# A change to a kernel

A Trainium2 kernel in raw Bass. Each change is traced through the code before it is run; then its result is given, and at the end why.

## The inputs

From the reference program:

~~~python
D_MODEL = 1024
BATCH = 1
SEQ = 256
DEPTH = 1
CHUNK = 64
EPS = 1e-6
GLA_HEADS = 4
GLA_DK = D_MODEL // 2
GLA_DV = D_MODEL
GLA_HK = GLA_DK // GLA_HEADS
GLA_HV = GLA_DV // GLA_HEADS
GLA_GATE_RANK = 16
GLA_GATE_NORMALIZER = 16.0
SSM_EXPAND = 2
SSM_DINNER = SSM_EXPAND * D_MODEL
SSM_HEADDIM = 64
SSM_HEADS = SSM_DINNER // SSM_HEADDIM
SSM_GROUPS = 8
SSM_HPG = SSM_HEADS // SSM_GROUPS
SSM_DSTATE = 128
SSM_CONV = 4
SSM_CONV_DIM = SSM_DINNER + 2 * SSM_GROUPS * SSM_DSTATE
MOE_GROUPS = 4
MOE_EPG = 8
MOE_EXPERTS = MOE_GROUPS * MOE_EPG
MOE_TOPK = 2
MOE_DFF = 256
N_BRANCH = 2
N_MOD = 6
IN_SIZES = (GLA_DK, GLA_DK, GLA_DV, GLA_DV, GLA_GATE_RANK, SSM_DINNER, SSM_CONV_DIM, SSM_HEADS, N_BRANCH * D_MODEL)
D_IN = GLA_DK + GLA_DK + GLA_DV + GLA_DV + GLA_GATE_RANK + SSM_DINNER + SSM_CONV_DIM + SSM_HEADS + N_BRANCH * D_MODEL
kernel_name = 'hybrid_gla_ssd_hmoe_adaln'
~~~

The reference program's inputs, by name, type and shape:

~~~text
x: float32 [1, 256, 1024]
c: float32 [1, 1024]
ada_w: float32 [1, 1024, 6144]
ada_b: float32 [1, 6144]
norm1_g: float32 [1, 1024]
w_in: float32 [1, 1024, 11312]
gla_w_gk2: float32 [1, 16, 512]
gla_b_gk: float32 [1, 512]
gla_norm_g: float32 [1, 256]
conv_w: float32 [1, 4, 4096]
conv_b: float32 [1, 4096]
dt_bias: float32 [1, 32]
a_log: float32 [1, 32]
d_skip: float32 [1, 32]
ssm_norm_g: float32 [1, 2048]
w_oa: float32 [1, 1024, 1024]
w_ob: float32 [1, 2048, 1024]
w_out: float32 [1, 1024, 1024]
norm2_g: float32 [1, 1024]
router_group_w: float32 [1, 1024, 4]
router_group_b: float32 [1, 4]
router_expert_w: float32 [1, 1024, 32]
router_expert_b: float32 [1, 32]
expert_w1: float32 [1, 4, 8, 1024, 256]
expert_w3: float32 [1, 4, 8, 1024, 256]
expert_w2: float32 [1, 4, 8, 256, 1024]
final_norm_g: float32 [1024]
~~~

## The kernel

This version passes the check below. Parts that the changes do not touch are left out, as marked.

~~~python
from contextlib import ExitStack
import concourse.bass as bass
import numpy as np
from concourse import mybir
F32, F32R, I32 = mybir.dt.float32, mybir.dt.float32r, mybir.dt.int32
ALU = mybir.AluOpType
ACT = mybir.ActivationFunctionType
AX_X = mybir.AxisListType.X
P = 128
T = 256
TT = T // P
D = 1024
KD = D // P
CH = 64
# ... lines 15 to 20 left out
E, EG, FF = 32, 8, 256
CW, HC = 512, 256
# ... lines 23 to 28 stand in the diff
for _n, _w in (("q", 512), ("k", 512), ("v", 1024), ("g", 1024), ("gk", RANK), ("z", DI), ("xbc", CONV_CH),
               ("dt", SH), ("gate", 2 * D)):
# ... lines 31 to 46 left out
PIECES = []
# ... lines 48 to 50 left out
PIECE_AT = {p_: i for i, p_ in enumerate(PIECES)}
SPLITS = [p_ for p_ in PIECES if p_[0] != "ada"]
SPLIT_AT = {p_: i for i, p_ in enumerate(SPLITS)}
# ... lines 54 to 86 left out
for _n in PLAN:
    if _n[0] == "unit":
        for _h in range(2):
            _at += 2 if _n[1] == "ob" else 1
            PIECES_OF[_n[1:], _h] = _at
# ... lines 92 to 98 stand in the diff
        rounded = {}
        def sb2(name, *dims):
            with nc.sbuf_tensor(name, [P, *dims], F32) as plain:
                pass
            rounded[name] = ctx.enter_context(nc.sbuf_tensor(name + "_rounded", [P, *dims], F32R))
            return plain
        def sem(name):
            return ctx.enter_context(nc.semaphore(name))
        ring = sb2("ring", SLOTS, KD, HC)
        x_sb = sb2("x_sb", TT, D)
        hT = sb2("hT", KD, T)
# ... lines 110 to 112 left out
        g_sb = sb2("g_sb", TT, D)
        r_z = sb2("r_z", 4096)
        r_xs = sb2("r_xs", 4096)
        r_bt = sb2("r_bt", 2048)
        r_ct = sb2("r_ct", 2048)
        r_btm = sb2("r_btm", 2048)
        r_lm = sb2("r_lm", 4096)
        r_st = sb2("r_st", 4096)
        r_pv = sb2("r_pv", 3, 512)
        def view(region, pattern, **kw):
            return region[:].rearrange(pattern, **kw)
# ... lines 124 to 157 left out
        gt2b = view(r_q, "p d -> p d")
        s2b, sh2b = r_ct[:, 0:D], r_ct[:, D:2 * D]
        diag = r_pv[:, 0:2, :]
        m_tmp = r_pv[:, 2, :]
# ... lines 162 to 181 stand in the diff
        gkT, wgk2 = r_z[0:RANK + 1, 2688:2688 + T], r_z[0:RANK + 1, 2944:2944 + 512]
        gk_ls = g_sb[:, 1]
# ... lines 184 to 199 left out
        wr, rb, lg, rt, rt4, mask, rank1, ohG, ohx, cnt, jv, jp, ix = (late[k] for k in (
            "wr", "rb", "lg", "rt", "rt4", "mask", "rank1", "ohG", "ohx", "cnt", "jv", "jp", "ix"))
        jt = r_k[:, 0:3 * JOBS * E].rearrange("p (a b) -> p a b", b=E)
# ... lines 203 to 209 stand in the diff
        upto = sb("upto", P)
        after = sb("after", P)
        earlier = sb("earlier", P)
# ... lines 213 to 219 stand in the diff
        cols = sb("cols", NCOL)
        rows = sb("rows", 3, SH)
        cact = sb("cact", KD)
        mod = sb("mod", 48)
        st = sb("st", 16)
# ... lines 225 to 229 left out
        gss = sb("gss", 1, TT, GH)
        sss = sb("sss", 1, TT, SG)
# ... lines 232 to 254 stand in the diff
        s_const = sem("s_const")
        s_pool = sem("s_pool_chain")
        s_dve = sem("s_dve_chain")
        s_act = sem("s_act_chain")
        (x_sq, xn_done, cact_done, sm_done, a_exp, dt_sp, dA_done, ones_done, conv_step, conv_done,
         silu_done, gk_in, gk_l, gk_done, kdec_done, eac_done, rhs_done, L_done, gO_sq, xdd_done, skip_done,
         y_done, y_sq, ob_done, diag_done, x2_sq, x2n_done, rt_in, rt_e, rt_in2, rt_e2, mask_ok,
         x3_sq, fin_done, out_done) = (
            sem(n) for n in (
# ... lines 264 to 270 left out
        def mix_wait(eng, name):
            bank, b, turn = mix(name)
            eng.wait_ge(bank_full[b], turn + 1)
            return bank
# ... lines 275 to 282 left out
        def unit_wait(eng, name, half):
            bank, b, turn = unit(name, half)
            eng.wait_ge(bank_full[b], turn + 1)
            return bank
        def unit_used(name, half):
            return bank_free[unit(name, half)[1]]
        def unit_taken(eng, name, half):
            _, b, turn = unit(name, half)
            eng.wait_ge(bank_free[b], turn + 1)
        def piece_used(eng, p_):
            kind, i, h, r = p_
            if kind == "ada":
                modulated(eng, i, h)
            elif p_ in HALVES:
                eng.wait_ge(half_read, HALVES.index(p_) + 1)
            elif p_ in OB_FIRST:
                eng.wait_ge(ob_read, OB_FIRST.index(p_) + 1)
            else:
                unit_wait(eng, (kind, i), h)
# ... lines 302 to 304 left out
        def low_of(p_):
            return rounded["ring"][:, PIECE_AT[p_] % LOADS]
        def high_of(p_):
            return rounded["ring"][:, LOADS + SPLIT_AT[p_] % HIGHS]
# ... lines 309 to 322 stand in the diff
            return ap.rearrange("p (h q) -> p h q", q=SP_)
        def over(ap, n):
            return ap.unsqueeze(len(ap.shape)).to_broadcast([*ap.shape, n])
        y_rows = nc.dram_tensor("y_rows", [(E + JOBS) * W, D], F32, kind="Internal").ap()
# ... lines 327 to 331 left out
        def modulated(eng, i, h=1):
            eng.wait_ge(ADA_SEM[i], 2 * ADA_TURN[i] + h + 1)
        def modulate(eng, i):
            if i >= 2:
                mix_wait(eng, ("ada", i - 2))
            pieces = [("ada", i, h, 0) for h in range(2)]
# ... lines 338 to 349 left out
            for k in range(KD):
                for h in range(2):
# ... lines 352 to 354 left out
                    else:
                        eng.wait_ge(chain_step[h], dve_steps[h])
# ... lines 357 to 365 left out
        def _(sp):
            rowsA = conv_w[0].rearrange("w (t p) -> (w t) p", p=P)
            sp.dma_start(stackA, rowsA).then_inc(s_stack, 16)
            at = 0
# ... lines 370 to 375 stand in the diff
                sp.dma_start(slot_of(p_), piece_src(p_)).then_inc(slot_full[n % LOADS], 16)
                if p_ == ("ada", 0, 1, 0):
                    sp.dma_start(x_sb[:], x[0].rearrange("(t p) d -> p t d", p=P)).then_inc(s_x, 16)
                if p_ == ("ada", 3, 1, 0):
                    sp.dma_start(wsm, small_w).then_inc(s_small, 16)
# ... lines 381 to 384 left out
                if p_ == ("oa", 1, 1, 0):
                    unit_wait(sp, ("gate", 3), 1)
                    sp.dma_start(x_sb[:], x[0].rearrange("(t p) d -> p t d", p=P)).then_inc(s_x, 16)
                if p_ == ("out", 1, 1, 0):
                    for h in range(2):
                        unit_taken(sp, ("oa", 1), h)
                    sp.dma_start(wr[:, :, 0:4], router_group_w[0].rearrange("(k p) n -> p k n", p=P)).then_inc(s_wr, 16)
# ... lines 392 to 426 stand in the diff
            extra = sp.value_load(jobs_i[0:1, JOBS:JOBS + 1], min_val=0, max_val=JOBS)
            with sp.If(extra > 0):
# ... lines 429 to 441 stand in the diff
                sp.wait_ge(fin_done, t + 1)
                sp.dma_start(out[0, t * P:(t + 1) * P, :], x_sb[:, t]).then_inc(out_done, 16)
            sp.wait_ge(out_done, 16 * TT)
        @block.gpsimd
        def _(pool):
# ... lines 447 to 475 left out
            for i in (1, 4, 5, 6, 7, 8):
                modulate(nc.gpsimd, i)
                if i == 1:
                    link(nc.gpsimd.memset(zeros, 0.0))
                    for i in range(JOBS * W // P):
                        pool.dma_start(y_rows[E * W + i * P:E * W + (i + 1) * P, :], zeros).then_inc(rows_zeroed, 16)
# ... lines 482 to 486 left out
            for j in range(4):
                b = j % 2
                if j == 0:
                    for name in [("gU", NC - 1, 0), ("gU", NC - 1, 1), ("cb", 0), ("cb", 1)]:
                        mix_wait(pool, name)
                if j >= 2:
                    for t in range(TT):
                        mix_wait(pool, ("diag", j - 2, t))
                    mix_wait(pool, ("U", j - 2, 2))
                src = xs[:, :, j * 512:(j + 1) * 512]
                for t in range(TT):
                    h = slice(8 * j, 8 * j + 8)
                    link(nc.gpsimd.tensor_tensor(heads(xdt[:, b, t]), heads(src[:, t]), over(dt[:, t, h], SP_), ALU.mult))
                    nc.gpsimd.tensor_tensor(heads(xdd[:, b, t]), heads(xdt[:, b, t]), over(dend[:, t, h], SP_),
# ... lines 501 to 513 stand in the diff
            pool.wait_ge(moe_done, 1)
# ... lines 515 to 521 left out
        def _(act):
# ... lines 523 to 527 left out
            split = [0]
# ... lines 529 to 538 left out
            for t in range(TT):
                ins = nc.scalar.activation(hT[:].rearrange("p k t -> p (k t)")[:, t * D:(t + 1) * D], x_sb[:, t], ACT.Square,
                                           accum_out=st[:, t:t + 1])
# ... lines 542 to 641 left out
            def ssd_squares(j):
                for t in range(TT):
                    act.wait_ge(y_done, 2 * j + t + 1)
                    for a in range(2):
# ... lines 646 to 650 left out
                        nc.scalar.activation(sq[:], z_tm[:, t, g * 256:(g + 1) * 256], ACT.Square,
                                             accum_out=sss[:, 0, t, g:g + 1]).then_inc(y_sq, 1)
# ... lines 653 to 687 left out
            for i in range(4):
                before((("ob", i // 2), i % 2))
                act.wait_ge(m_full, i + 1)
                nc.scalar.copy(m_parts[0][:, 2 * i:2 * i + 2], mT[:, 2 * i:2 * i + 2]).then_inc(m_hi, 1)
            before(PLAN[-1])
            for i in range(2):
                for t in range(TT):
# ... lines 695 to 697 left out
                    nc.scalar.activation(sq_d[:, 0:CW], x_sb[:, t, i * CW:(i + 1) * CW], ACT.Square,
                                         accum_out=st[:, 2 + 4 * i + t:3 + 4 * i + t]).then_inc(x2_sq, 1)
            for i in range(4):
                before(("x2T", i))
                bank = mix_wait(act, ("x2T", i))
                nc.scalar.copy(hT[:, 4 * (i % 2):4 * (i % 2) + 4, (i // 2) * P:(i // 2 + 1) * P],
                               bank[:].rearrange("p (k t) -> p k t", k=4)).then_inc(mix_used(("x2T", i)), 1)
            for t in range(TT):
                act.wait_ge(x2n_done, t + 1)
                nc.scalar.copy(h2_parts[0][:, t], h2[:, t]).then_inc(h2_hi, 1)
            act.wait_ge(rt_in, 1)
# ... lines 709 to 773 stand in the diff
                with act.Fori(1, extra + 1) as j:
                    act.wait_ge(x_sel, j)
                    for k in range(2):
                        ins = nc.scalar.copy(x_rows[:, 4 * k:4 * k + 4, :], ps[6 + k][:, 0:4 * W].rearrange(
# ... lines 778 to 791 stand in the diff
            def link(ins):
# ... lines 793 to 807 left out
            split = [0]
# ... lines 809 to 1106 left out
            def pick(dst, vals, top, w, tmp):
                link(nc.vector.tensor_tensor(tmp[:, :, 0:w], vals, top.to_broadcast([P, TT, w]), ALU.is_equal))
                link(nc.vector.tensor_tensor(tmp[:, :, 0:w], tmp[:, :, 0:w],
                                             w_down[:, 0:w].unsqueeze(1).to_broadcast([P, TT, w]), ALU.mult))
                link(nc.vector.reduce_max(R[23][:, :, 0:1], tmp[:, :, 0:w], AX_X))
                link(nc.vector.tensor_tensor(dst, tmp[:, :, 0:w], R[23][:, :, 0:1].to_broadcast([P, TT, w]), ALU.is_equal))
# ... lines 1113 to 1135 left out
            nc.vector.tensor_tensor(mask.rearrange("p t (g e) -> p t g e", g=4), over(R[2][:, :, 0:4], EG),
                                    R[19].unsqueeze(2).to_broadcast([P, TT, 4, EG]), ALU.mult).then_inc(mask_ok, 1)
            before("pos")
            bank = mix_wait(dve, "pos")
            dve.wait_ge(mask_ok, 1)
# ... lines 1141 to 1165 stand in the diff
            of_job, tmp_j, tmp_k = (jt[:, i * JOBS:(i + 1) * JOBS] for i in range(3))
            def extra_windows():
                link(nc.vector.tensor_scalar(need, cnt[:, 0], W + 0.5, None, ALU.is_ge))
                for n_w in range(2, T // W):
                    link(nc.vector.scalar_tensor_tensor(need, cnt[:, 0], n_w * W + 0.5, need, ALU.is_ge, ALU.add))
                link(nc.vector.tensor_tensor_scan(upto_e, need, need, 0.0, ALU.add, ALU.bypass))
                link(nc.vector.tensor_tensor(before_e, upto_e, need, ALU.subtract))
                link(nc.vector.tensor_tensor(of_job, wide(before_e), nth, ALU.is_le))
                link(nc.vector.tensor_tensor(tmp_j, wide(upto_e), nth, ALU.is_gt))
                link(nc.vector.tensor_tensor(of_job, of_job, tmp_j, ALU.mult))
                link(nc.vector.tensor_tensor(tmp_j, of_job, wide(count0[:, 0:E]), ALU.mult))
                link(nc.vector.reduce_sum(jv[:, 0], tmp_j, AX_X))
                link(nc.vector.tensor_tensor(tmp_k, of_job, wide(before_e), ALU.mult))
                link(nc.vector.reduce_sum(jv[:, 1], tmp_k, AX_X))
            def ranks_of_extra_windows():
                link(nc.vector.tensor_tensor(jv[:, 2], count1[:, 0:JOBS], jv[:, 1], ALU.subtract))
                for t in range(TT):
                    link(nc.vector.tensor_tensor(tmp_j, of_job, wide(rank1[:, t]), ALU.mult))
                    link(nc.vector.reduce_sum(jv[:, 3], tmp_j, AX_X))
                    link(nc.vector.scalar_tensor_tensor(jp[:, t], jv[:, 2], -float(W), jv[:, 3], ALU.mult, ALU.add))
                nc.vector.tensor_copy(jobs_i[:, 0:JOBS], jv[:, 0])
                nc.vector.tensor_copy(jobs_i[:, JOBS:JOBS + 1], upto_e[:, E - 1:E]).then_inc(jobs_ok, 1)
            def rows_of_outputs():
# ... lines 1189 to 1202 left out
            def row_numbers():
                link(nc.vector.tensor_scalar(ix[:, 3], ix[:, 0], W + 0.5, None, ALU.is_ge))
                link(nc.vector.scalar_tensor_tensor(ix[:, 4], ix[:, 2], float(E - 1), ix[:, 1], ALU.add, ALU.subtract))
                link(nc.vector.tensor_tensor(ix[:, 4], ix[:, 4], ix[:, 3], ALU.mult))
                link(nc.vector.tensor_tensor(ix[:, 4], ix[:, 4], ix[:, 1], ALU.add))
# ... lines 1208 to 1252 stand in the diff
                with dve.Fori(1, extra + 1) as j:
                    dve.wait_ge(x_free, j)
# ... lines 1255 to 1263 stand in the diff
                                                    ALU.mult, ALU.add))
                link(nc.vector.scalar_tensor_tensor(y_two[:, t, 0], y_two[:, t, 0], R[17][:, t, 0:1], gt2b, ALU.mult,
                                                    ALU.mult))
                nc.vector.tensor_tensor(x_sb[:, t], x_sb[:, t], y_two[:, t, 0], ALU.add).then_inc(y_sum, 1)
            dve.wait_ge(s_fng, 16)
            dve.wait_ge(x3_sq, TT)
# ... lines 1270 to 1274 left out
        def _(pe):
# ... lines 1276 to 1282 left out
            def mm(o, l, r, start=True, stop=True):
                return nc.tensor.matmul(o, l, r, start=start, stop=stop)
# ... lines 1285 to 1293 left out
            def split_product(o, l, r, start, stop):
# ... lines 1295 to 1305 left out
            def channel_major(u, src):
                n_r = 2 if u[0] == "ob" else 1
                for half in range(2):
                    bank, done = bank_of(u, half)
# ... lines 1310 to 1320 left out
            def token_major(u, src):
                for half in range(2):
                    w = parts((*u, half, 0))
                    for t in range(TT):
                        bank, done = bank_of(u, t)
# ... lines 1326 to 1531 left out
            ins.then_inc(full("router"), 1)
# ... lines 1533 to 1538 left out
            mm(bank[:, 2 * E:3 * E], ones[:], mask[:, 0], True, False)
            mm(bank[:, 2 * E:3 * E], ones[:], mask[:, 1], False, True).then_inc(full("pos"), 1)
            mix_taken(pe, ("x2T", 3))
# ... lines 1542 to 1629 stand in the diff
def by_partition(w):
    return np.ascontiguousarray(w.reshape(-1, P, w.shape[-1]).transpose(1, 0, 2))
def packed(inputs):
    w_in = inputs["w_in"][0]
    of = {"ada": inputs["ada_w"][0], "oa": inputs["w_oa"][0], "ob": inputs["w_ob"][0], "out": inputs["w_out"][0]}
    pieces = np.empty((len(PIECES), P, KD, HC), np.float32)
    for n, (kind, i, h, r) in enumerate(PIECES):
        w, at = (of[kind], 0) if kind in of else (w_in, OFF[kind])
# ... lines 1638 to 1646 stand in the diff
    nc = bacc.Bacc("TRN2", target_bir_lowering=False, num_devices=1)
    inputs = {name: np.asarray(a) for name, a in inputs.items()}
    laid_out = {name: np.ascontiguousarray(inputs[name]) for name in _INS}
# ... lines 1650 to 1658 left out
~~~

## The check

Each version is built for the chip and then run in the instruction-level simulator with its race detector on. The run must end, and the outputs must be finite and agree with the reference within bounds. A version can fail by a data race, a semaphore race, a deadlock, NaN or inf, wrong values, a read of memory that it has not written, or a refusal by the build. The simulator fills memory that was never written with NaN and refuses most reads of bytes that still belong to an earlier tile.

## Change 1, to the kernel above

~~~diff
--- before.py
+++ after.py
@@ -23,6 +23,7 @@
 SLOTS, LOADS, HIGHS = 8, 5, 3
 AHEAD = 2
 W = 64
+MOE_SLOTS = 16
 JOBS = 2 * T // W
 OFF = {}
 _at = 0
@@ -92,7 +93,7 @@
     PIECES_OF[_n] = _at
 def trunk(nc, x, c, ada_b, norm1_g, gla_w_gk2, gla_b_gk, gla_norm_g, conv_w, conv_b, dt_bias, a_log,
           d_skip, ssm_norm_g, norm2_g, router_group_w, router_group_b, router_expert_w,
-          router_expert_b, final_norm_g, pieces, small_w, w1_packed, w3_packed, w2_packed, out):
+          router_expert_b, final_norm_g, pieces, small_w, expert_pieces, out):
     with ExitStack() as ctx:
         def sb(name, *dims):
             return ctx.enter_context(nc.sbuf_tensor(name, [P, *dims], F32))
@@ -162,20 +163,20 @@
         h2 = view(r_v, "p (t d) -> p t d", t=TT)
         h2_parts = rounded["r_ct"][:].rearrange("p (t d) -> p t d", t=TT), rounded["r_v"][:].rearrange(
             "p (t d) -> p t d", t=TT)
-        two = lambda ap: ap.rearrange("p (b k d) -> p b k d", b=2, k=2)
-        w2_slot, w2_low, w2_high = two(r_z[:]), two(rounded["r_z"][:]), two(rounded["r_xs"][:])
-        w13_high = [v.rearrange("p (k f) -> p k f", k=KD) for v in (
-            rounded["g_sb"][:].rearrange("p t d -> p (t d)"), rounded["r_bt"][:], rounded["r_st"][:, 2048:],
-            rounded["hT"][:].rearrange("p k t -> p (k t)"))]
+        moe_slots = [r_z[:, 0:2048], r_z[:, 2048:4096], view(g_sb, "p t d -> p (t d)"), r_xs[:, 0:2048], r_xs[:, 2048:4096],
+                     r_st[:, 2048:4096]] + [ring[:, i].rearrange("p k n -> p (k n)") for i in (0, 4, 1, 5, 2, 6, 3, 7)] + [
+                     r_bt[:], view(hT, "p k t -> p (k t)")]
+        up_half = lambda s_: moe_slots[s_].rearrange("p (k n) -> p k n", k=KD)
+        down_w = lambda s_: moe_slots[s_].rearrange("p (f d) -> p f d", f=2)
         fng = r_k[:, 0:D]
-        sq_d = g_sb[:, 0]
-        pickS = rounded["r_pv"][:, 0, :].rearrange("p (b t e r) -> p b t e r", b=2, t=TT, e=2)
-        hsel = rounded["r_lm"][:].rearrange("p (b k e l r) -> p b k e l r", b=2, k=KD, e=2, l=2)
+        sq_d = r_lm[:, 0:D]
+        sq_end = r_xs[:, 0:D]
+        pickS = rounded["r_pv"][:, 0:2, :].rearrange("p b (t e r) -> p b t e r", t=TT, e=4)
+        hsel = view(r_lm, "p (b k e r) -> p b k e r", b=2, k=KD, e=4)
         x_rows = r_lm[:, 0:KD * W].rearrange("p (k r) -> p k r", k=KD)
-        up_sb = r_pv[:, 1, :]
-        hid_parts = [rounded["r_pv"][:, 2, i * 2 * 2 * W:(i + 1) * 2 * 2 * W].rearrange("p (b f) -> p b f", b=2)
-                     for i in range(2)]
-        y_row = r_st[0:W, 0:2 * D].rearrange("p (b d) -> p b d", b=2)
+        hid = r_pv[:, 2, 0:2 * P].rearrange("p (b f) -> p b f", b=2)
+        hidT = r_pv[:, 2, 2 * P:4 * P].rearrange("p (b f) -> p b f", b=2)
+        y_row = r_st[:, 0:2 * CW].rearrange("p (b d) -> p b d", b=2)
         y_two = view(r_lm, "p (t c d) -> p t c d", t=TT, c=2)
         stackA, stackB = r_z[:, 2048:2176], r_z[:, 2176:2304]
         wsm = r_z[:, 2304:2304 + KD * (RANK + SH)].rearrange("p (k n) -> p k n", k=KD)
@@ -203,7 +204,7 @@
         jobs_i = late["ints"][:, 0:JOBS + 1].bitcast(I32)
         rows_i = late["ints"][:, 12:16].bitcast(I32)
         sq = sb("sq", 256)
-        hid_s, hid = sq[:, 0:2 * W], sq[:, 2 * W:4 * W]
+        hid_s = sq[:].rearrange("p (b f) -> p b f", b=2)
         newton = sb("newton", 3, 16)
         ident = sb("ident", P)
         same = sb("same", P)
@@ -213,7 +214,6 @@
         count = sb("count", W + 1)
         count0, count1 = count[:, 0:W], count[:, 1:W + 1]
         upto1 = sb("upto1", CH)
-        fold = upto1
         inch = sb("inch", 2, P)
         ones = sb("ones", P)
         w_down = sb("w_down", 8)
@@ -232,23 +232,20 @@
         ps = [ctx.enter_context(nc.psum_tensor(f"ps{i}", [P, 512], F32)) for i in range(8)]
         slot_full = [sem(f"slot_full{i}") for i in range(LOADS)]
         ada_last, pool_step = sem("ada_last"), sem("pool_step")
-        w2_hi, w2_lo, w13_hi, w13_lo, up_taken, fold_full, silu_up, hid_ok, fold_ok, sel_hi = (sem(n) for n in (
-            "w2_hi w2_lo w13_hi w13_lo up_taken fold_full silu_up hid_ok fold_ok sel_hi").split())
         h2_hi, h2_lo = sem("h2_hi"), sem("h2_lo")
-        hid_mul, hid_hi = sem("hid_mul"), sem("hid_hi")
         chain_step = [sem(f"chain_step{h}") for h in range(2)]
-        w13_full = [sem(f"w13_full{i}") for i in range(4)]
+        moe_full = [sem(f"moe_full{i}") for i in range(MOE_SLOTS)]
         hi_ok, lo_ok, half_read, ob_read, ada_early, ada_late, h_full, h_hi, m_full, m_hi, ob_hi, oa_hi, h_lo = (
             sem(n) for n in ("hi_ok lo_ok half_read ob_read ada_early ada_late h_full h_hi m_full m_hi ob_hi oa_hi "
                              "h_lo").split())
         bank_full = [sem(f"bank_full{i}") for i in range(8)]
         bank_free = [sem(f"bank_free{i}") for i in range(8)]
-        w2_full, up_full, down_full, y_lo, y_hi, y_stored = (
-            [sem(f"{n}{i}") for i in range(4)] for n in ("w2_full", "up_full", "down_full", "y_lo", "y_hi", "y_stored"))
-        pick_ok, sel_full, sel_taken = ([sem(f"{n}{i}") for i in range(2)] for n in ("pick_ok", "sel_full", "sel_taken"))
-        (jobs_ok, x_free, x_loaded, x_pick, x_sel, x_taken, x_up, x_silu, x_hid, x_down, x_lo, x_hi, x_stored, moe_done,
+        y_stored = [sem(f"y_stored{i}") for i in range(4)]
+        pick_ok, sel_full, sel_taken, up_full, silu_up, hid_ok, turned, hid_back, down_full, y_out = (
+            sem(n) for n in "pick_ok sel_full sel_taken up_full silu_up hid_ok turned hid_back down_full y_out".split())
+        (jobs_ok, x_free, x_loaded, x_pick, x_sel, x_taken, x_up, x_silu, x_hid, x_turned, x_back, x_down, x_out, x_stored, moe_done,
          rows_ok, y_sum, rows_zeroed) = (sem(n) for n in (
-            "jobs_ok x_free x_loaded x_pick x_sel x_taken x_up x_silu x_hid x_down x_lo x_hi x_stored moe_done "
+            "jobs_ok x_free x_loaded x_pick x_sel x_taken x_up x_silu x_hid x_turned x_back x_down x_out x_stored moe_done "
             "rows_ok y_sum rows_zeroed").split())
         y_two_ok = [sem(f"y_two_ok{t}") for t in range(TT)]
         s_stack, s_x, s_small, s_rows, s_wr, s_fng = (sem(n) for n in ("s_stack", "s_x", "s_small", "s_rows", "s_wr", "s_fng"))
@@ -309,14 +306,8 @@
         def loaded(eng, p_):
             n = PIECE_AT[p_]
             eng.wait_ge(slot_full[n % LOADS], 16 * (n // LOADS + 1))
-        def wait_turn(eng, sems, i, c, per=1):
-            v = (i + (c // len(sems) + 1)) * per
-            if not isinstance(v, int) or v > 0:
-                eng.wait_ge(sems[c % len(sems)], v)
-        def wait_item(eng, one, i, c, n=4):
-            v = i * n + (c + 1)
-            if not isinstance(v, int) or v > 0:
-                eng.wait_ge(one, v)
+        def moe_loaded(eng, j):
+            eng.wait_ge(moe_full[j % MOE_SLOTS], 16 * (j // MOE_SLOTS + 1))
         def col(name, i=0, n=1):
             return cols[:, COL[name] + i:COL[name] + i + n]
         def heads(ap):
@@ -370,6 +361,8 @@
             for v, n in ((conv_b, 32), (ssm_norm_g, 16), (norm1_g, 8), (norm2_g, 8), (ada_b, 48), (c, 8), (gla_norm_g, 2)):
                 sp.dma_start(stackB[at:at + n, :], v[0].rearrange("(t p) -> t p", p=P)).then_inc(s_stack, 16)
                 at += n
+            def load_moe(j):
+                sp.dma_start(moe_slots[j % MOE_SLOTS], expert_pieces[j]).then_inc(moe_full[j % MOE_SLOTS], 16)
             for n, p_ in enumerate(PIECES):
                 if n >= LOADS:
                     piece_used(sp, PIECES[n - LOADS])
@@ -392,35 +385,35 @@
                     sp.dma_start(wr[:, :, 4:36], router_expert_w[0].rearrange("(k p) n -> p k n", p=P)).then_inc(s_wr, 16)
                     sp.dma_start(rb[:, 0:4], router_group_b[0].partition_broadcast(P)).then_inc(s_wr, 16)
                     sp.dma_start(rb[:, 4:36], router_expert_b[0].partition_broadcast(P)).then_inc(s_wr, 16)
-            w1v, w3v, w2v = w1_packed, w3_packed, w2_packed
+            mix_wait(sp, ("obT", 7))
+            load_moe(0)
+            load_moe(1)
+            for h in range(2):
+                unit_wait(sp, ("oa", 1), h)
+            load_moe(2)
             for h in range(2):
                 unit_wait(sp, ("ob", 1), h)
-            def load_w13(e, u):
-                sp.dma_start(ring[:, 2 * u], w1v[e]).then_inc(w13_full[u], 16)
-                sp.dma_start(ring[:, 2 * u + 1], w3v[e]).then_inc(w13_full[u], 16)
-            def load_w2(e, u):
-                sp.dma_start(w2_slot[:, u % 2], w2v[e]).then_inc(w2_full[u], 16)
+            load_moe(3)
+            load_moe(4)
+            for h in range(2):
+                unit_taken(sp, ("ob", 1), h)
+            load_moe(5)
             for u in range(4):
-                for p_ in PIECES[-LOADS:]:
-                    if PIECE_AT[p_] % LOADS in (2 * u, 2 * u + 1):
-                        piece_used(sp, p_)
-                for p_ in SPLITS[-HIGHS:]:
-                    if LOADS + SPLIT_AT[p_] % HIGHS in (2 * u, 2 * u + 1):
-                        piece_used(sp, p_)
-                load_w13(u, u)
-                if u < 2:
-                    load_w2(u, u)
-            with sp.Fori(1, E // 4) as i:
-                for u in range(4):
-                    wait_turn(sp, up_full, i, u - 4)
-                    load_w13(i * 4 + u, u)
-                    wait_turn(sp, down_full, i, u - 4)
-                    load_w2(i * 4 + (u - 2), (u - 2) % 4)
-            for u in range(2):
-                wait_turn(sp, down_full, E // 4 - 1, u)
-                load_w2(E - 2 + u, u + 2)
+                piece_used(sp, PIECES[u - LOADS])
+                piece_used(sp, SPLITS[u - HIGHS])
+                load_moe(6 + 2 * u)
+                load_moe(7 + 2 * u)
+            for t in range(TT):
+                unit_wait(sp, ("out", 1), t)
+            load_moe(14)
+            mix_wait(sp, "router")
+            load_moe(15)
+            for j in range(MOE_SLOTS, 3 * E):
+                e, part = divmod(j - MOE_SLOTS, 3)
+                sp.wait_ge(down_full if part == 2 else up_full, e + 1)
+                load_moe(j)
             for k in range(4):
-                sp.wait_ge(y_stored[k], 16 * (E // 4))
+                sp.wait_ge(y_stored[k], 32 * (E // 4))
             sp.wait_ge(jobs_ok, 1)
             sp.wait_ge(rows_zeroed, 16 * (JOBS * W // P))
             sp.sem_inc(x_free, 1)
@@ -429,13 +422,13 @@
                 with sp.Fori(1, extra + 1) as j:
                     sp.wait_ge(x_free, j)
                     e = sp.value_load(jobs_i[0:1, bass.ds(j - 1, 1)], min_val=0, max_val=E - 1)
-                    sp.dma_start(ring[:, 0], w1v[e]).then_inc(x_loaded, 16)
-                    sp.dma_start(ring[:, 1], w3v[e]).then_inc(x_loaded, 16)
-                    sp.dma_start(w2_slot[:, 0], w2v[e]).then_inc(x_loaded, 16)
-                    sp.wait_ge(x_lo, j)
-                    sp.wait_ge(x_hi, j)
-                    sp.dma_start(y_rows[bass.ds(j * W + (E - 1) * W, W), :], y_row[:, 0]).then_inc(x_stored, 16)
-                    sp.wait_ge(x_stored, j * 16)
+                    for h in range(3):
+                        sp.dma_start(moe_slots[h], expert_pieces[e * 3 + h]).then_inc(x_loaded, 16)
+                    sp.wait_ge(x_out, j)
+                    for h in range(2):
+                        sp.dma_start(y_rows[bass.ds(j * W + (E - 1) * W, W), h * CW:(h + 1) * CW],
+                                     y_row[h * W:(h + 1) * W, 0]).then_inc(x_stored, 16)
+                    sp.wait_ge(x_stored, j * 32)
                     sp.sem_inc(x_free, 1)
             sp.sem_inc(moe_done, 1)
             for t in range(TT):
@@ -501,13 +494,6 @@
                                             ALU.mult).then_inc(xdd_done, 1)
                     nc.gpsimd.tensor_tensor(heads(src[:, t]), heads(src[:, t]), over(rows[:, 2, h], SP_),
                                             ALU.mult).then_inc(skip_done, 1)
-            def w2_low_part(i, c_):
-                wait_item(pool, w2_hi, i, c_)
-                nc.gpsimd.tensor_tensor(w2_low[:, c_ % 2], w2_slot[:, c_ % 2], w2_high[:, c_ % 2].bitcast(F32), ALU.subtract
-                                        ).then_inc(w2_lo, 1)
-            with pool.Fori(0, E // 4) as i:
-                for c_ in range(4):
-                    w2_low_part(i, c_)
             pool.wait_ge(jobs_ok, 1)
             pool.dma_start(fng, final_norm_g.partition_broadcast(P)).then_inc(s_fng, 16)
             pool.wait_ge(rows_ok, 1)
@@ -709,65 +695,35 @@
             nc.scalar.activation(rt[:, 0, :, 0:4], rt[:, 0, :, 0:4], ACT.Exp).then_inc(rt_e, 1)
             act.wait_ge(rt_in2, 1)
             nc.scalar.activation(rt[:, 12, :, 0:1], rt[:, 12, :, 0:1], ACT.Exp).then_inc(rt_e2, 1)
-            def take_selected(i, d):
-                wait_turn(act, sel_full, i, d)
-                wait_turn(act, up_full, i, 2 * d - 3)
-                for k in range(2):
-                    ins = nc.scalar.copy(hsel[:, d % 2, 4 * k:4 * k + 4, :, 0], ps[6 + k][:].rearrange(
-                        "p (k e r) -> p k e r", k=4, e=2))
-                ins.then_inc(sel_hi, 1)
-            def take_up(i, c_):
-                wait_turn(act, up_full, i, c_)
-                wait_item(act, fold_full, i, c_ - 1)
-                nc.scalar.copy(up_sb, ps[0][:]).then_inc(up_taken, 1)
-            def silu_of(i, c_):
-                wait_item(act, fold_full, i, c_)
-                wait_item(act, hid_mul, i, c_ - 1)
-                nc.scalar.activation(hid_s, ps[1][:, 0:2 * W], ACT.Silu).then_inc(silu_up, 1)
-            def output_low(i, c_, e):
-                wait_turn(act, down_full, i, c_)
-                wait_turn(act, y_stored, i, c_ - 2, 16)
-                nc.scalar.copy(y_row[:, c_ % 2, 0:512], ps[2 + 2 * (c_ % 2)][0:W, :]).then_inc(y_lo[c_ % 4], 1)
-                wait_turn(act, y_lo, i, c_)
-                wait_turn(act, y_hi, i, c_)
-                act.dma_start(y_rows[bass.ds(e * W, W), :], y_row[:, c_ % 2]).then_inc(y_stored[c_ % 4], 16)
-            def w13_high_parts(i, c_):
-                wait_turn(act, w13_full, i, c_, 32)
-                wait_turn(act, up_full, i, c_ - 2)
-                for j in range(2):
-                    nc.scalar.copy(w13_high[(2 * c_ + j) % 4], ring[:, (2 * c_ + j) % 8]).then_inc(w13_hi, 1)
-            def w2_high_part(i, c_):
-                wait_turn(act, w2_full, i, c_, 16)
-                wait_turn(act, down_full, i, c_ - 2)
-                nc.scalar.copy(w2_high[:, c_ % 2], w2_slot[:, c_ % 2]).then_inc(w2_hi, 1)
-            def four_experts(i, last=False):
-                for c_ in range(4):
-                    left = 3 - c_ if last else 4
-                    if c_ % 2 == 0 and left >= 2:
-                        take_selected(i, c_ // 2 + 1)
-                    if left >= 1:
-                        take_up(i, c_ + 1)
-                    output_low(i, c_, i * 4 + c_)
-                    if left >= 1:
-                        silu_of(i, c_ + 1)
-                    if left >= 3:
-                        w13_high_parts(i, c_ + 3)
-                    if left >= 2:
-                        w2_high_part(i, c_ + 2)
-            for h in range(2):
-                unit_taken(act, ("ob", 1), h)
-            w13_high_parts(0, 0)
-            take_selected(0, 0)
-            w13_high_parts(0, 1)
-            for c_ in range(2):
-                w2_high_part(0, c_)
-            take_up(0, 0)
-            silu_of(0, 0)
-            w13_high_parts(0, 2)
-            four_experts(0)
-            with act.Fori(1, E // 4 - 1) as i:
-                four_experts(i)
-            four_experts(E // 4 - 1, last=True)
+            def rows_of_quarter(m):
+                act.wait_ge(sel_full, m + 1)
+                if m >= 8 and m % 4 == 0:
+                    act.wait_ge(up_full, m - 4)
+                nc.scalar.copy(hsel[:, m // 4 % 2, 2 * (m % 4):2 * (m % 4) + 2].rearrange("p k e r -> p (k e r)"),
+                               ps[4 + m % 4][:]).then_inc(sel_taken, 1)
+            def silu_of(e):
+                act.wait_ge(up_full, e + 1)
+                if e >= 2:
+                    act.wait_ge(hid_ok, e - 1)
+                nc.scalar.activation(hid_s[:, e % 2], ps[e % 2][:, 0:P], ACT.Silu).then_inc(silu_up, 1)
+            def output(e):
+                act.wait_ge(down_full, e + 1)
+                if e >= 2:
+                    act.wait_ge(y_stored[(e - 2) % 4], 32 * ((e - 2) // 4 + 1))
+                nc.scalar.copy(y_row[:, e % 2], ps[2 + e % 2][:]).then_inc(y_out, 1)
+                act.wait_ge(y_out, e + 1)
+                for h in range(2):
+                    act.dma_start(y_rows[e * W:(e + 1) * W, h * CW:(h + 1) * CW], y_row[h * W:(h + 1) * W, e % 2]).then_inc(
+                        y_stored[e % 4], 16)
+            for m in range(4):
+                rows_of_quarter(m)
+            silu_of(0)
+            for e in range(E):
+                if e + 1 < E:
+                    silu_of(e + 1)
+                if e + 4 < E:
+                    rows_of_quarter(e + 4)
+                output(e)
             act.wait_ge(jobs_ok, 1)
             extra = act.value_load(jobs_i[0:1, JOBS:JOBS + 1], min_val=0, max_val=JOBS)
             with act.If(extra > 0):
@@ -778,14 +734,14 @@
                             "p (k r) -> p k r", k=4))
                     ins.then_inc(x_taken, 1)
                     act.wait_ge(x_up, j)
-                    nc.scalar.activation(hid_s, ps[0][:, 0:2 * W], ACT.Silu).then_inc(x_silu, 1)
+                    nc.scalar.activation(hid_s[:, 0], ps[0][:, 0:P], ACT.Silu).then_inc(x_silu, 1)
                     act.wait_ge(x_down, j)
-                    nc.scalar.copy(y_row[:, 0, 0:512], ps[2][0:W, :]).then_inc(x_lo, 1)
+                    nc.scalar.copy(y_row[:, 0], ps[2][:]).then_inc(x_out, 1)
             for t in range(TT):
                 act.wait_ge(y_sum, t + 1)
                 if t:
                     act.wait_ge(x3_sq, t)
-                nc.scalar.activation(sq_d, x_sb[:, t], ACT.Square, accum_out=st[:, 4 + t:5 + t]).then_inc(x3_sq, 1)
+                nc.scalar.activation(sq_end, x_sb[:, t], ACT.Square, accum_out=st[:, 4 + t:5 + t]).then_inc(x3_sq, 1)
         @block.vector
         def _(dve):
             n = [0]
@@ -1141,25 +1097,14 @@
             nc.vector.scalar_tensor_tensor(rank1, bank[:, 0:TT * E].rearrange("p (t e) -> p t e", t=TT), 1.0, mask,
                                            ALU.add, ALU.mult)
             link(nc.vector.tensor_copy(cnt[:, 0], bank[:, TT * E:(TT + 1) * E]))
-            def pick(i, d, pair):
-                wait_turn(dve, sel_full, i, d - 2)
-                nc.vector.tensor_tensor(pickS[:, d % 2], over(rank1[:, :, bass.ds(pair * 2, 2)], W),
-                                        count1.unsqueeze(1).unsqueeze(1).to_broadcast([P, TT, 2, W]),
-                                        ALU.is_equal).then_inc(pick_ok[d % 2], 1)
-            pick(0, 0, 0)
-            pick(0, 1, 1)
-            nc.vector.tensor_tensor(fold[:], ident[:, 0:CH], ident[:, CH:P], ALU.add).then_inc(fold_ok, 1)
-            def w13_low_parts(i, c_):
-                for j in range(2):
-                    wait_item(dve, w13_hi, i, 2 * c_ + j, 8)
-                    nc.vector.tensor_tensor(rounded["ring"][:, (2 * c_ + j) % 8], ring[:, (2 * c_ + j) % 8],
-                                            w13_high[(2 * c_ + j) % 4].bitcast(F32), ALU.subtract).then_inc(w13_lo, 1)
-            def selected_low(i, d):
-                wait_item(dve, sel_hi, i, d, 2)
-                for k in range(2):
-                    ins = nc.vector.tensor_tensor(hsel[:, d % 2, 4 * k:4 * k + 4, :, 1], ps[6 + k][:].rearrange(
-                        "p (k e r) -> p k e r", k=4, e=2), hsel[:, d % 2, 4 * k:4 * k + 4, :, 0].bitcast(F32), ALU.subtract)
-                ins.then_inc(sel_taken[d % 2], 1)
+            def pick_quad(q):
+                if q >= 2:
+                    dve.wait_ge(sel_full, 4 * q - 4)
+                nc.vector.tensor_tensor(pickS[:, q % 2], over(rank1[:, :, 4 * q:4 * q + 4], W),
+                                        count1.unsqueeze(1).unsqueeze(1).to_broadcast([P, TT, 4, W]),
+                                        ALU.is_equal).then_inc(pick_ok, 1)
+            pick_quad(0)
+            pick_quad(1)
             need, upto_e, before_e = cnt[:, 1], cnt[:, 2], cnt[:, 3]
             wide = lambda ap: ap.unsqueeze(1).to_broadcast([P, JOBS, E])
             nth = over(count0[:, 0:JOBS], E)
@@ -1208,45 +1153,31 @@
                 link(nc.vector.scalar_tensor_tensor(ix[:, 4], ix[:, 4], float(W), ix[:, 0], ALU.mult, ALU.add))
                 link(nc.vector.tensor_scalar(ix[:, 4], ix[:, 4], -1.0, None, ALU.add))
                 nc.vector.tensor_copy(rows_i, ix[:, 4]).then_inc(rows_ok, 1)
-            def hidden(i, c_):
-                hi, lo = (v[:, c_ % 2] for v in hid_parts)
-                wait_item(dve, silu_up, i, c_)
-                wait_turn(dve, down_full, i, c_ - 2)
-                nc.vector.tensor_tensor(hid, ps[1][:, 2 * W:4 * W], hid_s, ALU.mult).then_inc(hid_mul, 1)
-                wait_item(dve, hid_mul, i, c_)
-                nc.vector.tensor_copy(hi, hid).then_inc(hid_hi, 1)
-                wait_item(dve, hid_hi, i, c_)
-                nc.vector.tensor_tensor(lo, hid, hi.bitcast(F32), ALU.subtract).then_inc(hid_ok, 1)
-            def output_high(i, c_):
-                wait_turn(dve, down_full, i, c_)
-                wait_turn(dve, y_stored, i, c_ - 2, 16)
-                nc.vector.tensor_copy(y_row[:, c_ % 2, 512:], ps[3 + 2 * (c_ % 2)][0:W, :]).then_inc(y_hi[c_ % 4], 1)
-            def four_experts(i, last=False, between=()):
-                for c_ in range(4):
-                    left = 3 - c_ if last else 4
-                    if c_ % 2 == 0:
-                        if not last:
-                            pick(i, c_ // 2 + 2, i * 2 + (c_ // 2 + 2))
-                        if left >= 2:
-                            selected_low(i, c_ // 2 + 1)
-                    output_high(i, c_)
-                    if left >= 1:
-                        hidden(i, c_ + 1)
-                    if left >= 3:
-                        w13_low_parts(i, c_ + 3)
-                    if c_ < len(between):
-                        between[c_]()
-            w13_low_parts(0, 0)
-            extra_windows()
-            selected_low(0, 0)
-            w13_low_parts(0, 1)
-            ranks_of_extra_windows()
-            hidden(0, 0)
-            w13_low_parts(0, 2)
-            four_experts(0)
-            with dve.Fori(1, E // 4 - 1) as i:
-                four_experts(i)
-            four_experts(E // 4 - 1, last=True, between=(rows_of_outputs, row_numbers))
+            def hidden(e):
+                dve.wait_ge(silu_up, e + 1)
+                if e >= 2:
+                    dve.wait_ge(turned, e - 1)
+                nc.vector.tensor_tensor(hid[:, e % 2], ps[e % 2][:, P:2 * P], hid_s[:, e % 2], ALU.mult).then_inc(hid_ok, 1)
+            def hidden_turned(e):
+                dve.wait_ge(turned, e + 1)
+                if e >= 2:
+                    dve.wait_ge(down_full, e - 1)
+                nc.vector.tensor_copy(hidT[:, e % 2], ps[e % 2][:, 2 * P:3 * P]).then_inc(hid_back, 1)
+            hidden(0)
+            for e in range(E):
+                if e % 4 == 2 and e // 4 + 2 < E // 4:
+                    pick_quad(e // 4 + 2)
+                hidden_turned(e)
+                if e + 1 < E:
+                    hidden(e + 1)
+                if e == 1:
+                    extra_windows()
+                if e == 2:
+                    ranks_of_extra_windows()
+                if e == 4:
+                    rows_of_outputs()
+                if e == 5:
+                    row_numbers()
             dve.wait_ge(jobs_ok, 1)
             extra = dve.value_load(jobs_i[0:1, JOBS:JOBS + 1], min_val=0, max_val=JOBS)
             with dve.If(extra > 0):
@@ -1255,9 +1186,9 @@
                     nc.vector.tensor_tensor(pickS[:, 0, :, 0, :], jp[:, :, bass.ds(j - 1, 1)].to_broadcast([P, TT, W]), count1.unsqueeze(1).to_broadcast([P, TT, W]), ALU.is_equal
                         ).then_inc(x_pick, 1)
                     dve.wait_ge(x_silu, j)
-                    nc.vector.tensor_tensor(hid, ps[0][:, 2 * W:4 * W], hid_s, ALU.mult).then_inc(x_hid, 1)
-                    dve.wait_ge(x_down, j)
-                    nc.vector.tensor_copy(y_row[:, 0, 512:], ps[3][0:W, :]).then_inc(x_hi, 1)
+                    nc.vector.tensor_tensor(hid[:, 0], ps[0][:, P:2 * P], hid_s[:, 0], ALU.mult).then_inc(x_hid, 1)
+                    dve.wait_ge(x_turned, j)
+                    nc.vector.tensor_copy(hidT[:, 0], ps[0][:, 2 * P:3 * P]).then_inc(x_back, 1)
             for t in range(TT):
                 dve.wait_ge(y_two_ok[t], 32)
                 link(nc.vector.scalar_tensor_tensor(y_two[:, t, 0], y_two[:, t, 1], R[12][:, t, 0:1], y_two[:, t, 0],
@@ -1542,88 +1473,76 @@
             for i in range(2):
                 for t in range(TT):
                     unit_taken(pe, ("out", i), t)
-            def gather(onehots, w, sel):
+            def gather(onehots, sel):
                 for k in range(KD):
                     for t in range(TT):
                         for n_, part in enumerate(h2_parts):
-                            ins = mm(ps[6 + k // 4][:, (k % 4) * w:(k % 4 + 1) * w], part[:, t, k * P:(k + 1) * P],
+                            ins = mm(ps[6 + k // 4][:, (k % 4) * W:(k % 4 + 1) * W], part[:, t, k * P:(k + 1) * P],
                                      onehots[:, t], t == 0 and n_ == 0, t == TT - 1 and n_ == 1)
                 ins.then_inc(sel, 1)
-            def up(s, bank, rows_, done):
-                for m in range(4):
-                    for k in range(KD):
-                        ins = mm(bank[:, m * W:(m + 1) * W], ring[:, 2 * s + m // 2, k, (m % 2) * P:(m % 2 + 1) * P], rows_[:, k], k == 0,
-                                 k == KD - 1)
+            def up(halves, bank, rows_, done):
+                for k in range(KD):
+                    for h in range(2):
+                        ins = mm(bank[h * W:(h + 1) * W, 0:HC], rows_[:, k], halves[h][:, k], k == 0, k == KD - 1)
                 ins.then_inc(done, 1)
-            def down(product, w2, hidden_, banks, done):
-                for n in range(2):
-                    for f in range(2):
-                        ins = product(banks[n][0:W, :], [v[:, f * W:(f + 1) * W] for v in hidden_],
-                                      [v[:, f, n * 512:(n + 1) * 512] for v in w2], f == 0, f == 1)
+            def down(w2, hidden_, bank, done):
+                for f in range(2):
+                    for h in range(2):
+                        ins = mm(bank[h * W:(h + 1) * W, :], hidden_[:, f * W:(f + 1) * W], w2[:, f, h * CW:(h + 1) * CW],
+                                 f == 0, f == 1)
                 ins.then_inc(done, 1)
-            def select(i, d):
-                wait_turn(pe, pick_ok, i, d)
-                wait_turn(pe, sel_taken, i, d - 1)
-                gather(pickS[:, d % 2], 2 * W, sel_full[d % 2])
-            def up_of(i, c_):
-                rows_ = hsel[:, (c_ // 2) % 2, :, c_ % 2]
-                wait_turn(pe, sel_taken, i, c_ // 2)
-                wait_item(pe, up_taken, i, c_ - 1)
-                for j in range(2):
-                    wait_item(pe, w13_lo, i, 2 * c_ + j, 8)
-                    hi, lo = w13_high[(2 * c_ + j) % 4], rounded["ring"][:, (2 * c_ + j) % 8]
-                    cs = slice(j * HC, (j + 1) * HC)
-                    for k in range(KD):
-                        if k == KD - 1:
-                            mm(ps[0][0:W, cs], rows_[:, k, 0], lo[:, k], False, False)
-                        ins = mm(ps[0][:, cs], rows_[:, k].rearrange("p l r -> p (l r)"), hi[:, k], k == 0, k == KD - 1)
-                        if k < KD - 1:
-                            mm(ps[0][0:W, cs], rows_[:, k, 0], lo[:, k], False, False)
-                ins.then_inc(up_full[c_ % 4], 1)
-            def fold_of(i, c_):
-                wait_item(pe, up_taken, i, c_)
-                wait_item(pe, hid_mul, i, c_ - 1)
-                for m in range(4):
-                    ins = mm(ps[1][:, m * W:(m + 1) * W], up_sb[:, m * P:(m + 1) * P], fold[:])
-                ins.then_inc(fold_full, 1)
-            def down_of(i, c_):
-                wait_item(pe, w2_lo, i, c_)
-                wait_item(pe, hid_ok, i, c_)
-                wait_turn(pe, y_lo, i, c_ - 2)
-                wait_turn(pe, y_hi, i, c_ - 2)
-                down(split_product, (w2_high[:, c_ % 2], w2_low[:, c_ % 2]),
-                     [v[:, c_ % 2] for v in hid_parts], ps[2 + 2 * (c_ % 2):4 + 2 * (c_ % 2)], down_full[c_ % 4])
-            def four_experts(i, last=False):
-                for c_ in range(4):
-                    left = 3 - c_ if last else 4
-                    if c_ % 2 == 0 and left >= 2:
-                        select(i, c_ // 2 + 1)
-                    if left >= 1:
-                        up_of(i, c_ + 1)
-                    down_of(i, c_)
-                    if left >= 1:
-                        fold_of(i, c_ + 1)
+            def select_quarter(m):
+                q, j = m // 4, m % 4
+                if j == 0:
+                    pe.wait_ge(pick_ok, q + 1)
+                if q:
+                    pe.wait_ge(sel_taken, m - 3)
+                for k in (2 * j, 2 * j + 1):
+                    for t in range(TT):
+                        for n_, part in enumerate(h2_parts):
+                            ins = mm(ps[4 + j][:, (k % 2) * 4 * W:(k % 2 + 1) * 4 * W], part[:, t, k * P:(k + 1) * P],
+                                     pickS[:, q % 2, t].rearrange("p e r -> p (e r)"), t == 0 and n_ == 0,
+                                     t == TT - 1 and n_ == 1)
+                ins.then_inc(sel_full, 1)
+            def up_of(e):
+                if e % 4 == 0:
+                    pe.wait_ge(sel_taken, e + 4)
+                for h in range(2):
+                    moe_loaded(pe, 3 * e + h)
+                up([up_half((3 * e + h) % MOE_SLOTS) for h in range(2)], ps[e % 2], hsel[:, e // 4 % 2, :, e % 4], up_full)
+            def turn_of(e):
+                pe.wait_ge(hid_ok, e + 1)
+                nc.tensor.transpose(ps[e % 2][:, 2 * P:3 * P], hid[:, e % 2], ident[:]).then_inc(turned, 1)
+            def down_of(e):
+                moe_loaded(pe, 3 * e + 2)
+                pe.wait_ge(hid_back, e + 1)
+                if e >= 2:
+                    pe.wait_ge(y_out, e - 1)
+                down(down_w((3 * e + 2) % MOE_SLOTS), hidT[:, e % 2], ps[2 + e % 2], down_full)
             pe.wait_ge(h2_lo, TT)
-            select(0, 0)
-            pe.wait_ge(fold_ok, 1)
-            up_of(0, 0)
-            fold_of(0, 0)
-            four_experts(0)
-            with pe.Fori(1, E // 4 - 1) as i:
-                four_experts(i)
-            four_experts(E // 4 - 1, last=True)
+            for m in range(4):
+                select_quarter(m)
+            up_of(0)
+            for e in range(E):
+                if e + 1 < E:
+                    up_of(e + 1)
+                turn_of(e)
+                if e + 4 < E:
+                    select_quarter(e + 4)
+                down_of(e)
             pe.wait_ge(jobs_ok, 1)
             extra = pe.value_load(jobs_i[0:1, JOBS:JOBS + 1], min_val=0, max_val=JOBS)
             with pe.If(extra > 0):
                 with pe.Fori(1, extra + 1) as j:
                     pe.wait_ge(x_pick, j)
-                    gather(pickS[:, 0, :, 0], W, x_sel)
+                    gather(pickS[:, 0, :, 0], x_sel)
                     pe.wait_ge(x_taken, j)
                     pe.wait_ge(x_loaded, j * 48)
-                    up(0, ps[0], x_rows, x_up)
+                    up([up_half(h) for h in range(2)], ps[0], x_rows, x_up)
                     pe.wait_ge(x_hid, j)
-                    down(lambda o, l, r, start, stop: mm(o, l[0], r[0], start, stop), (w2_slot[:, 0],), (hid,), ps[2:4],
-                         x_down)
+                    nc.tensor.transpose(ps[0][:, 2 * P:3 * P], hid[:, 0], ident[:]).then_inc(x_turned, 1)
+                    pe.wait_ge(x_back, j)
+                    down(down_w(2), hidT[:, 0], ps[2], x_down)
 _INS = ["x", "c", "ada_b", "norm1_g", "gla_w_gk2", "gla_b_gk", "gla_norm_g", "conv_w", "conv_b",
         "dt_bias", "a_log", "d_skip", "ssm_norm_g", "norm2_g", "router_group_w",
         "router_group_b", "router_expert_w", "router_expert_b", "final_norm_g"]
@@ -1638,9 +1557,15 @@
         at += i * CW + h * HC
         pieces[n] = by_partition(w[r * D:(r + 1) * D, at:at + HC])
     small = np.concatenate([w_in[:, OFF["gk"]:OFF["gk"] + RANK], w_in[:, OFF["dt"]:OFF["dt"] + SH]], axis=1)
-    experts = [np.ascontiguousarray(inputs[n][0].reshape(E, -1, P, inputs[n].shape[-1]).transpose(0, 2, 1, 3))
-               for n in ("expert_w1", "expert_w3", "expert_w2")]
-    return dict(zip(("pieces", "small_w", "w1_packed", "w3_packed", "w2_packed"), [pieces, by_partition(small)] + experts))
+    experts = np.empty((3 * E, P, KD * HC), np.float32)
+    for e in range(E):
+        g, i = divmod(e, EG)
+        w1, w3, w2 = (by_partition(inputs[n][0, g, i]) for n in ("expert_w1", "expert_w3", "expert_w2"))
+        for h in range(2):
+            fs = slice(h * P, (h + 1) * P)
+            experts[3 * e + h] = np.concatenate([w1[:, :, fs], w3[:, :, fs]], axis=2).reshape(P, -1)
+        experts[3 * e + 2] = w2.reshape(P, -1)
+    return {"pieces": pieces, "small_w": by_partition(small), "expert_pieces": experts}
 def kernel(**inputs):
     import concourse.bacc as bacc
     from concourse.bass_utils import run_bass_kernel_spmd
~~~

### Trace

1. The diff, hunk by hunk.
 - Constants and arguments: `MOE_SLOTS = 16`; `w1_packed, w3_packed, w2_packed` become `expert_pieces`.
 - Views: `moe_slots` over r_z, g_sb, r_xs, r_st, ring, r_bt, hT; new `pickS`, `hsel`, `hid`, `hidT`, `y_row`, `sq_d`, `sq_end`; `hid_s` doubled; `fold` removed.
 - Semaphores: `moe_full[16]`, and single counters `pick_ok, sel_full, sel_taken, up_full, silu_up, hid_ok, turned, hid_back, down_full, y_out`.
 - SP: `load_moe(j)` for 96 pieces; the extra-window loop loads three pieces.
 - Pool: `w2_low_part` removed.
 - ACT: `rows_of_quarter`, `silu_of`, `output`, unrolled over 32 experts.
 - DVE: `pick_quad`, `hidden`, `hidden_turned`.
 - PE: `select_quarter`, `up_of`, `turn_of`, `down_of`; banks 4..7 for selection, 0/1 for up and transpose, 2/3 for down.
 - Host: `expert_pieces` packed as [96, 128, 2048].

2. Shapes. `pickS` takes 2×512 columns: t=2, e=4, r=64 is 512. `hsel` is 2·8·4·64 = 4096, the size of r_lm. `hid` and `hidT` take 256 columns each of `r_pv[:, 2]`. `hid_s` is 2×128 = 256, the size of `sq`. `y_row` is r_st columns 0..1023 and slot 5 is columns 2048..4095, so they are disjoint. `moe_slots` lists 6 + 8 + 2 = 16 entries of 2048 columns. All fit.

3. Arithmetic. `up` puts tokens on partitions h·64.. with w1 half h in columns 0..127 and w3 half h in 128..255. `hidden` multiplies them into a [128, 128] tile, the transpose gives columns h·64.. for half h, and `down` uses `hidden_[:, f * W:(f + 1) * W]` with `w2[:, f, ...]`. Output half h lands on partitions h·64.. and its DMA writes columns h·512... The packing concatenates w1 and w3 halves in that order. The values are consistent.

4. Do the two interleaved groups in one bank clear each other's bits? h=0 writes partitions 0..63, h=1 writes 64..127. The Trainium skill's PSUM page states that a first matmul clears the bank only on the quadrants it writes, and that groups in different quadrants are independent. In `select_quarter` the two k groups share a bank, but each finishes before the next starts and uses other columns. No fault.

5. Are the ring slots free when loaded? Width counts give split pieces: q 2, k 2, v 4, g 4, z 8, xbc 16, gate 8, oa 4, ob 8 (two r), out 4, which is 60; ada at 6144 columns gives 24. The total is 84, so with 84 % 5 = 4 the last five pieces sit in slots 4, 0, 1, 2, 3. For u=0, `piece_used(sp, PIECES[u - LOADS])` covers slot 4; slot 0 holds piece 80, earlier than `SPLITS[-3]`, provided the plan ends with the out pieces (the list is built in omitted lines). u=1 touches rings 1 and 5, u=2 rings 2 and 6 after `SPLITS[-1]`, and u=3 rings 3 and 7 afterwards. `SPLITS[0]` at u=3 is a harmless extra wait. On this count the loads are covered.

6. Steady loads. Piece 16 reuses slot 0, last used by expert 0's up; `divmod(0, 3)` gives e=0, part 0, and waits `up_full` at 1. Piece 18 reuses slot 2 (expert 0's w2), part 2, waiting `down_full` at 1. Piece 95 reuses slot 15, previously piece 79, expert 26, part 1: divmod(79, 3) = (26, 1). The waits match their users.

7. Bank reuse. `up_of(e+2)` rewrites bank e%2 after `down_of(e)`, which waited `hid_back` at e+1; `turn_of(e)` had waited `hid_ok` at e+1, which itself needs silu. All readers are done. For bank 2 + e%2, `pe.wait_ge(y_out, e - 1)` covers expert e−2's copy. Nothing collides there.

8. Store counters. Each expert adds 32 to `y_stored[e % 4]`. ACT at e=2 waits y_stored[0] at 32, at e=31 y_stored[1] (expert 29) at 32·8 = 256. The final SP wait is 32·8. These agree.

9. Selection counters. Who raises `sel_taken`? Only `rows_of_quarter(m)`, once per m, after `act.wait_ge(sel_full, m + 1)`; `sel_full` rises only at the end of `select_quarter(m)`. One quad of four experts needs four quarters, and each quarter covers two of the eight k blocks.
 The PE prelude issues m = 0..3, then `up_of(0)`, whose wait is `sel_taken` at 4. ACT's prelude supplies exactly four. That passes.

10. PE loop by hand, in the order `up_of(e + 1)`, `turn_of(e)`, `select_quarter(e + 4)`, `down_of(e)`.
 - e=0: up_of(1), no selection wait; select_quarter(4) waits `sel_taken` at 1.
 - e=1: up_of(2), then select_quarter(5).
 - e=2: up_of(3), then select_quarter(6).
 - e=3: `up_of(4)` comes first. 4 % 4 is 0, so `pe.wait_ge(sel_taken, e + 4)` asks for 8.
 Selections issued so far are m = 0..6, seven. `sel_full` can be at most 7, hence `sel_taken` at most 7. Quarter 7 is `select_quarter(e + 4)` at e=3, which stands behind `up_of(4)` on the same PE stream.

11. Could another engine supply the eighth count? ACT's order at e=3 is silu_of(4), rows_of_quarter(7), output(3). silu_of(4) waits `up_full` at 5, which only `up_of(4)` raises; rows_of_quarter(7) would wait `sel_full` at 8. ACT therefore blocks too, and no other printed line increments `sel_taken`. The extra-window path uses `x_taken`. DVE sits at `hidden(4)`, waiting `silu_up` at 5, after `hidden_turned(3)`, itself waiting for `turn_of(3)`, which PE has not reached. SP stalls on `up_full` or `down_full`. Nothing can release the PE.

12. Does the first reuse of hsel or pickS fail earlier? Quarter 4 writes hsel half 1, distinct from half 0, and pick_quad(1) is issued up front. `pick_quad(2)` at e=2 waits `sel_full` at 4, already met. ACT's `m >= 8` wait comes later. No earlier fault arises from these.

13. The r_lm scratch. `sq_d` moves from g_sb to `r_lm[:, 0:D]`; other users of r_lm at that stage lie in omitted lines, so nothing is concluded. `sq_end` in r_xs is written after `y_sum`, with all down products finished. Matmuls on plain fp32 views and fp32 transposes against `ident` are legal operand kinds on their face; the selection keeps rounded operands on both sides.

14. Weighing. The PE wait for `sel_taken` at 8, before the instruction leading to the eighth increment, holds on every schedule and does not depend on data. It comes early in the expert loop, at expert 3 of 32. The remaining doubts (plan order, r_lm users) are only possible and rest on unseen lines. The forecast is a hang.

Verdict before the run: it deadlocks (chance of passing: 3 in 100).

### Result

The version deadlocked.

~~~text
DeadlockException: Deadlock detected!
simulate(): machine quiescent with 5 timeline(s) still parked — deadlock:
  Core 0: ACT waits for PE, PE waits for ACT.
  The program has branches, so an instruction said to be still to come may never run.
  Core 0: ACT is stuck at I-1303 (EventSemaphore, just before kernel.py:708): up_full (Sem163) is 4 and must be >= 5. PE I-7329 (Matmult, kernel.py:1215) would add 1, but comes 16 instructions after I-7313, where PE is stuck; 27 more instructions would add to it.
  Core 0: PE is stuck at I-7313 (EventSemaphore, just before kernel.py:1215): sel_taken (Sem162) is 7 and must be >= 8. ACT I-1306 (TensorCopy, kernel.py:702) would add 1, but comes 2 instructions after I-1303, where ACT is stuck; 24 more instructions would add to it.
  Core 0: PL is stuck at I-718 (EventSemaphore, just before kernel.py:503): rows_ok (Sem185) is 0 and must be >= 1. DVE I-3069 (TensorCopy, kernel.py:1155) would add 1, but comes 28 instructions after I-3020, where DVE is stuck.
  Core 0: SP is stuck at I-295 (DMACopy, kernel.py:365): down_full (Sem168) is 3 and must be >= 4. PE I-7347 (Matmult, kernel.py:1215) would add 1, but comes 30 instructions after I-7313, where PE is stuck; 28 more instructions would add to it.
  Core 0: DVE is stuck at I-3020 (EventSemaphore, just before kernel.py:1165): turned (Sem166) is 3 and must be >= 4. PE I-7331 (Matmult, kernel.py:1515) would add 1, but comes 17 instructions after I-7313, where PE is stuck; 28 more instructions would add to it.
~~~

## Trying a fix

Steps 10 and 11 found this: PE I-7313 is `up_of(4)` wanting `sel_taken` 8 at 7, and ACT I-1303 is `silu_of(4)` wanting `up_full` 5 at 4. Quarter 7 must precede expert 4's up on PE and its silu on ACT; reordering one stream alone leaves the cycle.

~~~diff
--- before.py
+++ after.py
@@ -720,8 +720,8 @@
             silu_of(0)
             for e in range(E):
+                if e + 4 < E:
+                    rows_of_quarter(e + 4)
                 if e + 1 < E:
                     silu_of(e + 1)
-                if e + 4 < E:
-                    rows_of_quarter(e + 4)
                 output(e)
             act.wait_ge(jobs_ok, 1)
@@ -1525,9 +1525,9 @@
             up_of(0)
             for e in range(E):
+                if e + 4 < E:
+                    select_quarter(e + 4)
                 if e + 1 < E:
                     up_of(e + 1)
                 turn_of(e)
-                if e + 4 < E:
-                    select_quarter(e + 4)
                 down_of(e)
             pe.wait_ge(jobs_ok, 1)
~~~

At e=3 both streams handle quarter 7 before expert 4, so `sel_taken` reaches 8. Quarter 8 needs `pick_ok` 3, `sel_taken` 5 and `up_full` 4, all supplied by earlier instructions; later quads repeat this. No buffer or count changes. The remaining risk is a fault after expert 3 that the hang hid, such as the final use of r_lm or r_xs, or numerical bounds with plain fp32 products. The printed waits cover the reuse, so passing is likely. Chance of passing: 86 in 100.

The patched version passed the check.

The pass confirms that quarter 7 now reaches both streams before expert 4, and no second fault showed; the patched version was not run on a chip. The patch cures the fault and adds no wait. With it, `select_quarter(e + 4)` no longer stands between `turn_of(e)` and the wait for `hid_back` in `down_of(e)`. Neither swap was run alone.

## Why change 1 failed

The deciding rule is in the code: a wait cannot be met by an increment placed behind it in the streams involved. Before the change, `select(i, c_ // 2 + 1)` issued a whole pair's selection ahead of `up_of(i, c_ + 1)`, and ACT called `take_selected` ahead of `take_up`. The debugging page of the Trainium skill lists unsatisfiable semaphore waits as a cause of hangs, so a chip would hang too; not run on a chip.

The trace in hindsight. The forecast was right, and by the real cause. Steps 10 and 11 decided it, with the PE short of one quarter and ACT blocked in front of the copy that would count it.

One statement in step 11 is false: "DVE sits at `hidden(4)`, waiting `silu_up` at 5". DVE is at `hidden_turned(3)`, which stands earlier, waiting for `turned` at 4 with the value 3.

Step 5 rested on piece order from omitted lines, and step 13 left r_lm users open. The patched version leaves those parts unchanged and passes, which settles them for the simulator only. No second fault was named.

To carry over. When a change splits a prefetch into several parts per group and spreads them over loop trips, count the parts issued before the first consumer of the next group on each stream, including the order inside the trip.
